# A change to a kernel

A Trainium2 kernel in Tile for eight cores. Each change is traced through the code before it is run; then its result is given, and at the end why.

## The inputs

From the reference program:

~~~python
D_MODEL = 2048
BATCH = 1
SEQ = 256
DEPTH = 2
RMS_EPS = 1e-6
GLA_WIDTH = D_MODEL // 2
GLA_HEADS = 4
GLA_KEY_WIDTH = GLA_WIDTH // 2
GLA_DK = GLA_KEY_WIDTH // GLA_HEADS
GLA_DV = GLA_WIDTH // GLA_HEADS
GLA_GATE_RANK = 16
GLA_GATE_TAU = 16.0
GLA_CHUNK = 64
GLA_SPLITS = (GLA_KEY_WIDTH, GLA_KEY_WIDTH, GLA_WIDTH, GLA_WIDTH, GLA_GATE_RANK)
GLA_COLS = sum(GLA_SPLITS)
RWKV_WIDTH = D_MODEL - GLA_WIDTH
RWKV_HEAD = 64
RWKV_HEADS = RWKV_WIDTH // RWKV_HEAD
RWKV_DECAY_LORA = max(32, int(round(1.8 * RWKV_WIDTH ** 0.5 / 32)) * 32)
RWKV_AAA_LORA = max(32, int(round(1.8 * RWKV_WIDTH ** 0.5 / 32)) * 32)
RWKV_GATE_LORA = max(32, int(round(0.6 * RWKV_WIDTH ** 0.8 / 32)) * 32)
RWKV_SPLITS = (RWKV_WIDTH, RWKV_WIDTH, RWKV_WIDTH, RWKV_DECAY_LORA, RWKV_AAA_LORA, RWKV_GATE_LORA)
RWKV_COLS = sum(RWKV_SPLITS)
RWKV_LN_EPS = RWKV_HEAD * 1e-5
MIX_IN_COLS = GLA_COLS + RWKV_COLS
MOBA_HEADS = 16
MOBA_HD = D_MODEL // MOBA_HEADS
MOBA_BLOCK = 256
~~~

The reference program's inputs, by name, type and shape, before any split over the cores:

~~~text
x: bfloat16 [1, 256, 2048]
norm_mix: bfloat16 [2, 2048]
norm_ffn: bfloat16 [2, 2048]
norm_final: bfloat16 [2048]
mix_in_w: bfloat16 [1, 2048, 6448]
gla_gate_w2: bfloat16 [1, 16, 512]
gla_gate_b: bfloat16 [1, 512]
gla_norm: bfloat16 [1, 256]
rwkv_mu: bfloat16 [1, 3360]
rwkv_w0: bfloat16 [1, 1024]
rwkv_w2: bfloat16 [1, 64, 1024]
rwkv_a0: bfloat16 [1, 1024]
rwkv_a2: bfloat16 [1, 64, 1024]
rwkv_g2: bfloat16 [1, 160, 1024]
rwkv_k_k: bfloat16 [1, 1024]
rwkv_k_a: bfloat16 [1, 1024]
rwkv_r_k: bfloat16 [1, 16, 64]
rwkv_ln_w: bfloat16 [1, 1024]
rwkv_ln_b: bfloat16 [1, 1024]
mix_out_w: bfloat16 [1, 2048, 2048]
attn_qkv_w: bfloat16 [1, 2048, 6144]
attn_out_w: bfloat16 [1, 2048, 2048]
ffn_gate_w: bfloat16 [2, 2048, 5632]
ffn_up_w: bfloat16 [2, 2048, 5632]
ffn_down_w: bfloat16 [2, 5632, 2048]
~~~

## The kernel

This version passes the check below. Parts that the changes do not touch are left out, as marked.

~~~python
import math
import numpy as np
from concourse import mybir
import concourse.bass as bass
AX = ("core_a", "core_b", "hbm")
BF = mybir.dt.bfloat16
F32 = mybir.dt.float32
U16 = mybir.dt.uint16
I32 = mybir.dt.int32
ACT = mybir.ActivationFunctionType
OP = mybir.AluOpType
XY = mybir.AxisListType
PE = mybir.EngineType.PE
ORD = {PE, mybir.EngineType.DVE, mybir.EngineType.Activation}
G8 = [list(range(8))]
KAPPA = -0.6065306597126334
K2 = 0.5 * KAPPA
SYNC = mybir.DependencyInfo(mybir.DependencyClass.Sync, mybir.DependencyReason.DATA)
NOSYNC = mybir.DependencyInfo(mybir.DependencyClass.NoSync, mybir.DependencyReason.DATA)
def input_shard_spec():
    col = (None, None, AX)
    return {
        "mix_in_w": col, "mix_out_w": col, "attn_out_w": col,
        "ffn_gate_w": col, "ffn_up_w": col, "ffn_down_w": (None, AX, None),
        "norm_ffn": (None, AX), "norm_final": (AX,),
        "rwkv_w0": (None, AX), "rwkv_a0": (None, AX), "rwkv_k_k": (None, AX), "rwkv_k_a": (None, AX),
        "rwkv_ln_w": (None, AX), "rwkv_ln_b": (None, AX), "rwkv_r_k": (None, AX, None),
        "rwkv_w2": col, "rwkv_a2": col, "rwkv_g2": col,
        "gla_gate_w2": (None, None, ("core_a", "core_b")), "gla_gate_b": (None, ("core_a", "core_b")),
        "gla_norm": (None, "hbm"),
    }
EARLY = ("dl", "twa", "sqk", "th", "km", "rn", "kn", "am", "E2", "fk", "sg")
MERGE = ("n2", "d20", "d21", "d30", "d31", "dl00", "dl01", "dl10", "dl11", "X00", "X01", "X10", "X11")
def const_tables():
# ... lines 35 to 39 left out
    def blk(b):
        return (i[:, None] // b == i[None, :] // b).astype(np.float32)
# ... lines 42 to 47 left out
    cb = np.concatenate(cols + [hm, ones, ones], 1)
    t = i[:, None]
    s = np.arange(256)[None, :]
    D = (s - (t + 128)).astype(np.float32)
    M = np.where(D <= 0, 0.0, -1e30).astype(np.float32)
# ... lines 53 to 58 left out
C_M4, C_B8, C_LEV, C_B64, C_HM, C_ONE = 0, 512, 640, 1152, 1280, 1282
def kernel(tc, ins, outs):
# ... lines 61 to 67 left out
    pid = nc.partition_id()
    V, S, T, GP = nc.vector, nc.scalar, nc.tensor, nc.gpsimd
    dma = nc.sync.dma_start
    NCB = cb_np.shape[1]
    with tc.sbuf_pool(name="wp", bufs=1) as wp, tc.sbuf_pool(name="sb", bufs=1) as sb, \
# ... lines 73 to 76 left out
        def ov(h, region, shape, dt, name):
            n = int(np.prod(shape[1:])) * (4 if dt == F32 else 2)
            o = bump.get((h, region), 6688 if region == "m" else 0)
            bump[(h, region)] = o + (n + 31) // 32 * 32
            return (mx0, mx1)[h].tile(shape, dt, name=name, offset=o)
        later_tiles = {}
        def lt(h, shape, dt, name):
            if (h, name) not in later_tiles:
                later_tiles[(h, name)] = ov(h, "l", shape, dt, f"{name}_l{h}")
            return later_tiles[(h, name)]
        def pt(name, bank):
            return psp.tile([128, 512], F32, name=name, tag=f"{bank}_{half[0]}")
        def ptb(name, bank):
            return psp.tile([128, 8, 128], BF, name=name, tag=f"{bank}_{half[0]}")
        def mm(out, lhsT, rhs, start=True, stop=True):
            return T.matmul(out, lhsT, rhs, start=start, stop=stop)
        def rsqrt_mean(y, ss, n, eps, nm):
            t = sb.tile([128, 2], F32, name="nt_" + nm)
            V.tensor_scalar(t[:, 0:1], ss, 0.5 / n, 0.5 * eps, OP.mult, OP.add)
            V.tensor_scalar(y.bitcast(I32), t[:, 0:1].bitcast(I32), -0.5, 1597463007.0 - 2.0 ** 22, OP.mult, OP.add)
            for _ in range(2):
                V.scalar_tensor_tensor(t[:, 1:2], y, t[:, 0:1], y, OP.mult, OP.mult)
                V.scalar_tensor_tensor(y, t[:, 1:2], 1.5, y, OP.subtract, OP.mult)
        g2 = nc.gpsimd.dma_start
        idt = sb.tile([128, 128], BF, name="idt")
        pr0 = sb.tile([16, 128], BF, name="pr0")
        x_sb = [sb.tile([128, 2048], BF, name=f"x_sb{h}", tag=f"t1{h}") for h in range(2)]
        wm = wp.tile([128, 16, 806], BF, name="wm", tag="w_a")
        def ld_wm(a, b):
            dma(out=wm[:, a:b, :], in_=ins["mix_in_w"][0, a * 128:b * 128, :].rearrange("(k p) c -> p k c", p=128))
        q2 = nc.scalar.dma_start
        pr = sb.tile([12, 128], BF, name="pr")
# ... lines 109 to 119 left out
        ident = idt[:]
        lw2 = sb.tile([128, 5, 128], BF, name="lw2")
        V.memset(lw2[:], 0.0)
        for r_, nm in ((6, "rwkv_w0"), (7, "rwkv_a0"), (8, "rwkv_k_k"), (9, "rwkv_k_a"), (11, "gla_gate_b")):
# ... lines 124 to 128 left out
        cb = sb.tile([128, NCB], BF, name="cb")
# ... lines 130 to 132 left out
        pr2 = sb.tile([6, 128], BF, name="pr2")
        dma(out=pr2[0:2, :], in_=ins["norm_mix"][1, bass.ds(pid * 256, 256)].rearrange("(k p) -> k p", p=128))
        dma(out=pr2[2:6, :], in_=ins["norm_ffn"][:, :].rearrange("l (k p) -> (l k) p", p=128))
        fb = sb.tile([128, 640], BF, name="fb")
# ... lines 137 to 140 left out
        def wdma(out, in_, gate=None):
            i = dma(out=out, in_=in_)
            if gate:
                tc.add_manual_dep(i.ins, pins[gate].ins.name, SYNC, reason="gate")
            if len(flight) >= 3:
                tc.add_manual_dep(i.ins, flight[-3].ins.name, SYNC, reason="throttle")
            elif flight_gate:
                tc.add_manual_dep(i.ins, flight_gate[0].ins.name, SYNC, reason="gate")
            flight.append(i)
        flight_gate = []
        wmo = wp.tile([128, 16, 256], BF, name="wmo", tag="w_o")
        wg, wu, wd = [None, None], [None, None], [None, None]
        def load_mo():
            for c in range(4):
                wdma(wmo[:, 4 * c:4 * c + 4, :], ins["mix_out_w"][0, c * 512:(c + 1) * 512, :].rearrange("(k p) c -> p k c", p=128))
        def load_gu(l):
            wg[l] = [wp.tile([128, 2, 704], BF, name=f"wg{l}{c}", tag=f"w_g{c}") for c in range(8)]
            wu[l] = [wp.tile([128, 2, 704], BF, name=f"wu{l}{c}", tag=f"w_u{c}") for c in range(8)]
            for c in range(8):
                wdma(wg[l][c][:], ins["ffn_gate_w"][l, c * 256:(c + 1) * 256, :].rearrange("(k p) c -> p k c", p=128))
                wdma(wu[l][c][:], ins["ffn_up_w"][l, c * 256:(c + 1) * 256, :].rearrange("(k p) c -> p k c", p=128))
        def load_dn(l):
            wd[l] = wp.tile([128, 6, 2048], BF, name=f"wd{l}", tag="w_a")
            for k in range(5):
                wdma(wd[l][:, k, :], ins["ffn_down_w"][l, k * 128:(k + 1) * 128, :], "qk1" if l and k == 0 else None)
            wdma(wd[l][0:64, 5, :], ins["ffn_down_w"][l, 640:704, :])
# ... lines 167 to 170 left out
        pb0 = sb.tile([128, 16], BF, name="pb0")
        V.tensor_copy(pb0[:], p0[:, 0, 0:16])
        hres = [sb.tile([128, 2, 128], F32, name=f"hres{h}") for h in range(2)]
        Pgb = wp.tile([128, 2, 8, 806], BF, name="Pgb", tag="w_p")
        Pg = [Pgb[:, h, :, :] for h in range(2)]
        xgb = sb.tile([128, 2, 16, 128], BF, name="xgb", tag="t2")
        pps, sss, pk_ = {}, {}, {}
        def x_tr(h, c):
            half[0] = h
            p = ptb(f"xt{h}{c}", f"c{c}")
            for k in range(8):
                T.transpose(p[:, k, :], x_sb[h][:, (8 * c + k) * 128:(8 * c + k + 1) * 128], ident)
            for a in (0, 4):
                k = 8 * c + a
                V.tensor_tensor(xgb[:, h, k:k + 4, :], p[:, a:a + 4, :], pb0[:, k:k + 4].unsqueeze(2).to_broadcast([128, 4, 128]), OP.mult)
        def x_ss(h):
            ss = sss[h] = sb.tile([128, 2], F32, name=f"ssx{h}")
            sq = (mx0, mx1)[h].tile([128, 2048], BF, name=f"sqx{h}", offset=2048)
            S.activation(sq[:], x_sb[h][:], ACT.Square, accum_out=ss[:, 0:1])
            rsqrt_mean(ss[:, 1:2], ss[:, 0:1], 2048, 1e-6, f"x{h}")
            half[0] = h
            pps[h] = [pt(f"pp{h}{j}", "bg"[j]) for j in range(2)]
        def proj_k(h, k):
            for j in range(2):
                i = mm(pps[h][j][:, 0:403], xgb[:, h, k, :], wm[:, k, j * 403:(j + 1) * 403], k == 0, k == 15)
                if j == 0:
                    pk_[h, k] = i
        def proj_send(h):
            ss, pp = sss[h], pps[h]
            po = (mx0, mx1)[h].tile([128, 806], BF, name=f"po{h}", offset=6144)
            S.activation(po[:, 0:403], pp[0][:, 0:403], ACT.Copy, scale=ss[:, 1:2])
            i = V.tensor_scalar(po[:, 403:806], pp[1][:, 0:403], ss[:, 1:2], None, OP.mult)
            if h == 0:
                flight_gate.append(i)
            with tc.collective(replica_groups=G8, shared_outs=[Pg[h]], sems=1, stream=f"s{h}") as cc:
                i = cc.remote_dma_broadcast_einops(Pg[h], po[:], remote_sem=cc.sems[0], repeat="R p f -> S p R f")
                cc.wait_inc(cc.sems[0], i, acquire=[Pg[h]])
        def own_x(h):
            half[0] = h
            p = ptb(f"xr{h}", "g")
            for c in range(2):
                T.transpose(p[:, c, :], x_sb[h][:, bass.ds(pid * 256 + c * 128, 128)], ident)
            S.copy(hres[h][:], p[:, 0:2, :])
            if h == 0:
                T.transpose(p[:, 2, 0:6], pr2[:, :], ident[0:6, 0:6])
                V.tensor_copy(pf[:, 0:5], p[:, 2, 0:5])
                V.tensor_copy(pf[:, 17:18], p[:, 2, 5:6])
        x_ss(0)
        x_ss(1)
        with tc.manual_schedule(engines={PE}):
# ... lines 221 to 241 left out
        pf = sb.tile([128, 28], F32, name="pf")
# ... lines 243 to 252 left out
        gc16 = sb.tile([128, 2], F32, name="gc16")
        V.memset(gc16[:, 0:1], -1.0 / 16)
        V.memset(gc16[:, 1:2], 1.0 / 16)
        rkb = sb.tile([128, 2], BF, name="rkb")
        V.tensor_scalar(rkb[:], cb[:, C_HM:C_HM + 2], pf[:, 15:16], None, OP.mult)
        ones_t = sb.tile([128, 128], F32, name="ones_t")
        V.memset(ones_t[:], 1.0)
        ones_f = ones_t[:]
        m4 = cb[:, C_M4:C_M4 + 512].bitcast(U16)
        m8 = cb[:, C_B8:C_B8 + 128].bitcast(U16)
        minc = cb[:, C_M4 + 128:C_M4 + 256].bitcast(U16)
        one_b = cb[:, C_ONE:C_ONE + 1]
        stA = {}
        trw = [sb.tile([128, 6, 132], BF, name=f"trw{h}") for h in range(2)]
        V.memset(trw[0][:, :, 0:1], 0.0)
        attm_ = [sb.tile([128, 128], BF, name=f"attm{h}") for h in range(2)]
        sc4_ = [[sb.tile([128, 4, 128], BF, name=f"sc4{h}{j}") for j in range(2)] for h in range(2)]
        nd1_ = [sb.tile([128, 2, 128], BF, name=f"nd1{h}") for h in range(2)]
        CS_ = [sb.tile([128, 129], F32, name=f"CS{h}") for h in range(2)]
        for h in range(2):
# ... lines 273 to 276 left out
            V.memset(CS_[h][:, 0:1], 0.0)
        lns, tanhs, pins, later = {}, {}, {}, []
        def mixer(h, oT):
            half[0] = h
            P = Pg[h].rearrange("p r f -> p (r f)")
            attm, sc4, nd1, CS = attm_[h], sc4_[h], nd1_[h], CS_[h]
            def w(shape, dt, nm):
                reg = "e" if nm in EARLY else "t" if nm in MERGE else "m"
                return ov(h, reg, shape, dt, f"{nm}_{h}")
            def after(pin, i):
                if h == 1:
                    tc.add_manual_dep(i.ins, pins[pin].ins.name, NOSYNC, reason="order")
            def before(k, i):
                if h == 0:
                    tc.add_manual_dep(pk_[1, k].ins, i.ins.name, NOSYNC, reason="order")
            def tanh(out, in_, **kw):
                i = S.activation(out, in_, ACT.Tanh, **kw)
                if h == 1:
                    for l in lns[0]:
                        tc.add_manual_dep(i.ins, l.ins.name, NOSYNC, reason="act table")
                tanhs.setdefault(h, []).append(i)
            def ln(out, in_, **kw):
                i = S.activation(out, in_, ACT.Ln, **kw)
                tc.add_manual_dep(i.ins, lnset.ins.name, NOSYNC, reason="act table")
                lns.setdefault(h, []).append(i)
            hd = pid // 2
            pr_ = ptb(f"prw{h}", "b")
            i = T.transpose(pr_[:, 3, :], P[:, 6160:6288], ident)
            if h == 1:
                tc.add_manual_dep(i.ins, pins["sc0"].ins.name, NOSYNC, reason="order")
            T.transpose(pr_[:, 4, :], P[:, 6288:6416], ident)
            T.transpose(pr_[:, 5, :], P[:, 6320:6448], ident)
            for j in range(3):
                before(7, T.transpose(pr_[:, j, :], P[:, bass.ds(pid * 128 + 3088 + 1024 * j, 128)], ident))
            tr = trw[h]
            if h == 1:
                V.tensor_copy(tr[:, :, 0:1], trw[0][:, :, 128:129])
            V.tensor_copy(tr[:, 3:6, 1:129], pr_[:, 3:6, :])
            S.copy(tr[:, 0:3, 1:129], pr_[:, 0:3, :])
            pg = ptb(f"pgla{h}", "g")
            T.transpose(pg[0:16, 2, :], P[:, 3072:3088], ident)
            T.transpose(pg[:, 0, :], P[:, bass.ds(hd * 128, 128)], ident)
            before(8, T.transpose(pg[:, 1, :], P[:, bass.ds(hd * 128 + 512, 128)], ident))
            lr = w([128, 6, 128], BF, "lr")
            dl = w([128, 6, 128], BF, "dl")
            V.tensor_tensor(dl[:, 3:6, :], tr[:, 3:6, 0:128], tr[:, 3:6, 1:129], OP.subtract)
            def shift(j):
                V.scalar_tensor_tensor(lr[:, j, :], dl[:, j, :], pf[:, 5 + j:6 + j], tr[:, j, 1:129], OP.mult, OP.add)
            shift(3)
            twa = w([128, 128], BF, "twa")
            tanh(twa[:], lr[:, 3, :])
            pwa = pt(f"pwa{h}", "c0")
            before(9, mm(pwa[:, 128:256], lw2[:, 1, :], lr[:, 3, :]))
            before(10, mm(pwa[:, 0:128], lw2[:, 0, :], twa[:]))
            V.tensor_tensor(dl[:, 0:3, :], tr[:, 0:3, 0:128], tr[:, 0:3, 1:129], OP.subtract)
            shift(1)
            th = w([128, 2, 128], F32, "th")
            tanh(th[:, 0, :], pwa[:, 0:128], scale=0.5, bias=pf[:, 18:19])
            tanh(th[:, 1, :], pwa[:, 128:256], scale=0.5, bias=pf[:, 19:20])
            sqk = w([128, 128], BF, "sqk")
            S.activation(sqk[:], lr[:, 1, :], ACT.Square, scale=pf[:, 13:14])
            pk = pt(f"pk{h}", "c1")
            before(12, mm(pk[:, 0:128], cb[:, C_B64:C_B64 + 128], sqk[:]))
            shift(0)
            V.tensor_tensor_scan(CS[:, 1:129], ones_f, th[:, 0, :], 0.0, OP.add, OP.add)
            km = w([128, 2], F32, "km")
            V.tensor_scalar(km[:], pf[:, 23:25], CS[:, 64:65], None, OP.mult)
            rn = w([128, 128], F32, "rn")
            V.tensor_scalar(rn[:], pk[:, 0:128], 1e-24, None, OP.max)
            shift(4)
            shift(5)
            for j in (2,):
                m_ = pf[:, 5 + j:6 + j]
                GP.tensor_scalar(lr[:, j, :], dl[:, j, :], m_, None, OP.mult)
                GP.tensor_tensor(lr[:, j, :], lr[:, j, :], tr[:, j, 1:129], OP.add)
            sg = w([128, 2, 128], F32, "sg")
            sgb = w([128, 2, 128], BF, "sgb")
            tanh(sg[:], lr[:, 4:6, :], scale=0.5)
            og = P[:, bass.ds(pid * 128 + 2048, 128)]
            gq = w([128, 128], F32, "gq")
            tanh(gq[:], og, scale=0.5)
            gl = w([16, 128], BF, "gl")
            V.tensor_copy(gl[:], pg[0:16, 2, :])
            qk_ = w([128, 2, 128], BF, "qkT")
            S.copy(qk_[:], pg[:, 0:2, :])
            pz = pt(f"pz{h}", "g")
            before(12, mm(pz[:, 0:128], lw2[0:16, 4, :], gl[:]))
            az = w([128, 128], F32, "az")
            S.activation(az[:], pz[:, 0:128], ACT.Abs, bias=pf[:, 16:17])
            S.activation(az[:], az[:], ACT.Exp, scale=-1.0)
            la = w([128, 128], F32, "la")
            V.tensor_scalar(la[:], pz[:, 0:128], pf[:, 16:17], 0.0, OP.add, OP.min)
            lnset = S.preload_act_table_set("natural_log_exp_and_others")
            for t_ in tanhs[h]:
                tc.add_manual_dep(lnset.ins, t_.ins.name, NOSYNC, reason="act table")
            ln(rn[:], rn[:], scale=2.0 ** 20)
            S.activation(rn[:], rn[:], ACT.Exp, scale=-0.5, bias=pf[:, 22:23])
            E1 = w([128, 129], F32, "E1")
            E2 = w([128, 128], F32, "E2")
            S.activation(E1[:], CS[:], ACT.Exp, scale=K2, bias=km[:, 0:1])
            S.activation(E2[:], CS[:, 1:129], ACT.Exp, scale=-K2, bias=km[:, 1:2])
            ln(az[:], az[:], bias=1.0)
            fk = w([128, 128], F32, "fk")
            S.activation(fk[:], th[:, 1, :], ACT.Identity, scale=pf[:, 20:21], bias=pf[:, 21:22])
            V.tensor_tensor(fk[:], fk[:], lr[:, 1, :], OP.mult)
            am = w([128, 128], F32, "am")
            S.activation(am[:], th[:, 1, :], ACT.Identity, scale=-0.5, bias=pf[:, 25:26])
            kn = w([128, 128], F32, "kn")
            V.scalar_tensor_tensor(kn[:], lr[:, 1, :], pf[:, 13:14], rn[:], OP.mult, OP.mult)
            V.tensor_tensor(am[:], am[:], kn[:], OP.mult)
            rk = w([128, 2, 128], BF, "rk")
            bt = w([128, 128], BF, "bt")
            kt = w([128, 128], BF, "kt")
            V.tensor_tensor(rk[:, 0, :], kn[:], E1[:, 0:128], OP.mult)
            V.tensor_tensor(bt[:], am[:], E2[:], OP.mult)
            V.tensor_tensor(rk[:, 1, :], lr[:, 0, :], E1[:, 1:129], OP.mult)
            V.tensor_tensor(kt[:], fk[:], E2[:], OP.mult)
            rkk = w([128, 128], BF, "rkk")
            GP.tensor_tensor(rkk[:], lr[:, 0, :], fk[:], OP.mult)
            psc = [pt(f"psc{h}{j}", f"c{j}") for j in range(2)]
            for j in range(2):
                q = slice(64 * j, 64 * j + 64)
                mm(psc[j][:, 256:512], bt[q, :], rk[q, :, :])
            for j in range(2):
                V.copy_predicated(nd1[:, j, :], m8, psc[j][:, 256:384])
            for j in range(2):
                q = slice(64 * j, 64 * j + 64)
                pins[f"sc{h}"] = mm(psc[j][:, 0:256], kt[q, :], rk[q, :, :])
            pn = ptb(f"pn{h}", "b")
            for j in range(2):
                T.transpose(pn[:, j, :], nd1[:, j, :], ident)
            nd0 = w([128, 2, 128], BF, "nd0")
            S.copy(nd0[:], pn[:, 0:2, :])
            p1 = w([128, 2, 2, 128], BF, "p1")
            after("oT0", GP.tensor_tensor(p1[:, :, 1, :], nd1[:], ident.unsqueeze(1).to_broadcast([128, 2, 128]), OP.add))
            V.tensor_tensor(p1[:, :, 0, :], nd0[:], ident.unsqueeze(1).to_broadcast([128, 2, 128]), OP.add)
            S.activation(sgb[:], sg[:], ACT.Identity, scale=0.5, bias=pf[:, 26:27])
            for j in range(2):
                V.copy_predicated(sc4[j][:].rearrange("p a t -> p (a t)"), m4, psc[j][:])
            lv = w([128, 2, 4, 128], BF, "lv")
            for j in range(2):
                i = GP.tensor_tensor(lv[:, j, :, :], sc4[j][:, 2, :].unsqueeze(1).to_broadcast([128, 4, 128]),
                                 cb[:, C_LEV:C_LEV + 512].rearrange("p (l t) -> p l t", l=4), OP.mult)
                after("oT0", i)
            def evac(j, dst, src):
                if h == 0 and j == 1:
                    V.tensor_copy(dst, src)
                else:
                    S.copy(dst, src)
            pa = pt(f"pa{h}", "b")
            pav = pa[:].rearrange("p (j a t) -> p j a t", j=2, a=2)
            for j in range(2):
                mm(pav[:, j, 0, :], nd1[:, j, :], nd0[:, j, :])
                mm(pav[:, j, 1, :], nd0[:, j, :], nd1[:, j, :])
            n2 = w([128, 2, 2, 128], BF, "n2")
            S.copy(n2[:], pav[:])
            def grow(name, j, d, parts, extra=None):
                p = pt(name, f"c{j}")
                v = p[:, 0:384].rearrange("p (a t) -> p a t", a=3)
                with tc.manual_schedule(engines={PE}):
                    mm(v[:, 0:2, :], ident, d, True, False)
                    for a_ in range(2):
                        mm(v[:, a_, :], parts[a_][0], parts[a_][1], False, a_ == 1)
                    if extra:
                        mm(v[:, 2, :], extra[0], extra[1])
                return v
            ds = []
            for j in range(2):
                v = grow(f"pb{h}{j}", j, p1[:, j], ((n2[:, j, 1, :], p1[:, j, 0, :]), (p1[:, j, 0, :], n2[:, j, 1, :])),
                         (n2[:, j, 0, :], n2[:, j, 1, :]))
                d = w([128, 3, 128], BF, f"d2{j}")
# ... lines 448 to 464 left out
            def solve_rhs():
                s0 = None
                if h == 1:
                    s0 = w([128, 128], BF, "s0")
                    em = w([128, 1], F32, "em")
                    S.activation(em[:], CS[:, 64:65], ACT.Exp, scale=K2)
                    V.tensor_scalar(s0[:], stA["rw"][:], em[:], None, OP.mult)
                prh = pt(f"prh{h}", "g")
                with tc.manual_schedule(engines={PE}):
                    if h == 1:
                        mm(prh[:, 0:128], rk[:, 0, :], s0[:], True, False)
                    for j in range(2):
                        v_ = slice(64 * j, 64 * j + 64)
                        mm(prh[:, v_], sc4[j][:, 0, :], vt[:, 0, v_], h == 0, h == 0 or j == 1)
                rhs = w([128, 128], BF, "rhs")
                S.copy(rhs[:], prh[:, 0:128])
                return s0, rhs
            if h == 0:
                s0, rhs = solve_rhs()
            pG = pt(f"pG{h}", "g")
            mm(pG[:, 0:128], sgb[:, 0, :], lw2[:, 2, :], True, False)
            mm(pG[:, 0:128], sgb[:, 1, :], lw2[:, 3, :], False, True)
            mm(pG[:, 128:130], rkk[:], rkb[:])
            bon = w([128, 130], F32, "bon")
            S.copy(bon[:], pG[:, 0:130])
            BB = w([128, 128], F32, "BB")
            LG = w([128, 128], F32, "LG")
            for j in range(2):
                v_ = slice(64 * j, 64 * j + 64)
                V.scalar_tensor_tensor(BB[:, v_], vt[:, 0, v_], bon[:, 128 + j:129 + j], fb[:, 128 + 64 * j:192 + 64 * j], OP.mult, OP.add)
            after("oT0", GP.tensor_tensor(BB[:], BB[:], bon[:, 0:128], OP.mult))
            after("oT0", GP.tensor_tensor(LG[:], fb[:, 0:128], bon[:, 0:128], OP.mult))
            for l in range(4):
                for j in range(2):
                    d = ds[j]
                    px = pt(f"px{h}{l}{j}", f"c{j}")
                    i = mm(px[:, 0:128], lv[:, j, l, :], d[:, 0, :])
                    if h == 1 and l == 0:
                        tc.add_manual_dep(i.ins, pins["op0"].ins.name, NOSYNC, reason="order")
                    if h == 1 and l == 1:
                        later.append(i)
                    X = w([128, 128], BF, f"X{l % 2}{j}")
                    evac(j, X[:], px[:, 0:128])
                    dn = w([128, 2, 128], BF, f"dl{l % 2}{j}")
                    if l < 3:
                        v = grow(f"py{h}{l}{j}", j, d[:, 0:2, :], ((d[:, 1, :], X[:]), (X[:], d[:, 1, :])))
                        evac(j, dn[:], v[:, 0:2, :])
                    else:
                        py = pt(f"py{h}{l}{j}", f"c{j}")
                        with tc.manual_schedule(engines={PE}):
                            mm(py[:, 0:128], ident, d[:, 1, :], True, False)
                            mm(py[:, 0:128], X[:], d[:, 1, :], False, True)
                        evac(j, dn[:, 1, :], py[:, 0:128])
                    ds[j] = dn
            if h == 1:
                s0, rhs = solve_rhs()
            pu = pt(f"pu{h}", "b")
            for j in range(2):
                v_ = slice(64 * j, 64 * j + 64)
                mm(pu[:, v_], ds[j][:, 1, :], rhs[:, v_])
            U = w([128, 128], BF, "U")
            S.copy(U[:], pu[:, 0:128])
            pY = pt(f"pY{h}", "c0")
            with tc.manual_schedule(engines={PE}):
                if h == 1:
                    mm(pY[:, 0:128], rk[:, 1, :], s0[:], True, False)
                    for j in range(2):
                        v_ = slice(64 * j, 64 * j + 64)
                        mm(pY[:, v_], sc4[j][:, 1, :], vt[:, 0, v_], False, False)
                    for j in range(2):
                        v_ = slice(64 * j, 64 * j + 64)
                        mm(pY[:, v_], sc4[j][:, 3, :], U[:, v_], False, j == 1)
                else:
                    for j in range(2):
                        v_ = slice(64 * j, 64 * j + 64)
                        mm(pY[:, v_], sc4[j][:, 1, :], vt[:, 0, v_], True, False)
                        mm(pY[:, v_], sc4[j][:, 3, :], U[:, v_], False, True)
            st = w([128, 2, 6], F32, "st")
            mv = w([128, 2, 2], F32, "mv")
            rs = w([128, 2], F32, "rs")
            yn = w([128, 128], F32, "yn")
            oc = w([128, 2, 128], BF, "oc")
# ... lines 547 to 549 left out
            for j in range(2):
                V.bn_aggr(mv[:, j, :], st[:, j, :])
            for j in range(2):
                v_ = slice(64 * j, 64 * j + 64)
                V.scalar_tensor_tensor(yn[:, v_], pY[:, v_], mv[:, j, 0:1], LG[:, v_], OP.subtract, OP.mult)
            i = S.activation(rs[:], mv[:, :, 1], ACT.Ln, bias=pf[:, 27:28])
            tc.add_manual_dep(i.ins, lnset.ins.name, NOSYNC, reason="act table")
            S.activation(rs[:], rs[:], ACT.Exp, scale=-0.5)
            for j in range(2):
                v_ = slice(64 * j, 64 * j + 64)
                lasty = V.scalar_tensor_tensor(oc[:, 1, v_], yn[:, v_], rs[:, j:j + 1], BB[:, v_], OP.mult, OP.add)
            if h == 0:
                pS = pt("pS", "c1")
                with tc.manual_schedule(engines={PE}):
                    mm(pS[:, 0:128], vt[:, 1, :], vt[:, 0, :], True, False)
                    mm(pS[:, 0:128], vt[:, 2, :], U[:], False, True)
                srw = sb.tile([128, 128], F32, name="srw")
                V.scalar_tensor_tensor(srw[:], pS[:, 0:128], E1[:, 128:129], cb[:, C_B64:C_B64 + 128], OP.mult, OP.mult)
                stA["rw"] = srw
            GP.tensor_scalar(gq[:], gq[:], 0.5, 0.5, OP.mult, OP.add)
            GP.tensor_tensor(gq[:], gq[:], og, OP.mult)
            GP.tensor_tensor(gq[:], gq[:], fb[:, 256:384], OP.mult)
            V.tensor_tensor(la[:], la[:], az[:], OP.subtract)
            gc = w([128, 128], F32, "gc")
            V.tensor_tensor_scan(gc[:], ones_f, la[:], 0.0, OP.mult, OP.add)
            gm = w([128, 2], F32, "gm")
            V.tensor_scalar(gm[:], gc16[:], gc[:, 63:64], None, OP.mult)
            gE = w([128, 2, 128], F32, "gE")
            S.activation(gE[:, 0, :], gc[:], ACT.Exp, scale=1.0 / 16, bias=gm[:, 0:1])
            S.activation(gE[:, 1, :], gc[:], ACT.Exp, scale=-1.0 / 16, bias=gm[:, 1:2])
            qt = w([128, 128], BF, "qt")
            ktl = w([128, 128], BF, "ktl")
# ... lines 582 to 592 left out
                V.tensor_scalar(gs0[:], stA["gl"][:], gem[:], None, OP.mult)
# ... lines 594 to 606 left out
            if h == 0:
# ... lines 608 to 615 left out
                sgl = sb.tile([128, 256], F32, name="sgl")
# ... lines 617 to 619 left out
            for c in range(2):
                i = T.transpose(pot[:, c, :], oc[:, c, :], ident)
                tc.add_manual_dep(i.ins, lasty.ins.name, NOSYNC, reason="order")
            pins[f"oT{h}"] = S.copy(oT[:], pot[:, 0:2, :])
        bias = sb.tile([128, 2, 256], F32, name="bias")
        def make_bias():
            cf = lt(0, [128, 512], F32, "cf")
            slo = sb.tile([128, 2], F32, name="slo")
            g2(out=cf[:], in_=cf_d[:, 0:512])
            g2(out=slo[:], in_=sl_d[bass.ds(pid, 1), :].to_broadcast([128, 2]))
            g2(out=fb[:, 384:640], in_=ins["norm_final"][:].unsqueeze(0).to_broadcast([128, 256]))
            for j in range(2):
                i = V.scalar_tensor_tensor(bias[:, j, :], cf[:, 0:256], slo[:, j:j + 1], cf[:, 256:512], OP.mult, OP.add)
                tc.add_manual_dep(i.ins, pins["ff00"].ins.name, NOSYNC, reason="order")
        def gather(h, dst, src):
            with tc.collective(replica_groups=G8, shared_outs=[dst], sems=1, stream=f"s{h}") as cc:
                i = cc.remote_dma_broadcast_einops(dst, src, remote_sem=cc.sems[0], repeat="R p f -> S p R f")
                cc.wait_inc(cc.sems[0], i, acquire=[dst])
        def a2a(h, dst, src):
            with tc.collective(replica_groups=G8, shared_outs=[dst], sems=1, stream=f"s{h}") as cc:
                i = cc.remote_dma_broadcast_einops(dst, src, remote_sem=cc.sems[0], rearrange="R p S f -> S p R f")
                cc.wait_inc(cc.sems[0], i, acquire=[dst])
        oTt = [sb.tile([128, 2, 128], BF, name=f"oT{h}") for h in range(2)]
        oAllb = sb.tile([128, 2, 8, 256], BF, name="oAllb", tag="t2")
        oAll = [oAllb[:, h, :, :] for h in range(2)]
        pay = [sb.tile([128, 258], BF, name=f"pay{h}") for h in range(2)]
        hAll = [lt(h, [128, 8, 258], BF, "hAll") for h in range(2)]
        zrt = [sb.tile([128, 8, 256], BF, name=f"zr{h}", tag=f"t1{h}") for h in range(2)]
# ... lines 648 to 650 left out
        def hi_lo(h, ss):
            V.tensor_copy(pay[h][:, 256:257], ss)
            V.tensor_tensor(pay[h][:, 257:258], ss, pay[h][:, 256:257], OP.subtract)
        def gcols(stage):
            return ((2, 3), (0, 1), (4, 17))[stage]
        phs = {}
        def sqs(h, stage):
            half[0] = h
            sqh = lt(h, [128, 256], BF, "sqh")
            g = gcols(stage)
            S.activation(sqh[:].rearrange("p (c t) -> p c t", c=2), hres[h][:], ACT.Square)
            for c in range(2):
                V.tensor_scalar(pay[h][:, c * 128:(c + 1) * 128], hres[h][:, c, :], pf[:, g[c]:g[c] + 1], None, OP.mult)
        def pss(h):
            half[0] = h
            sqh = lt(h, [128, 256], BF, "sqh")
            p = pt(f"pss{h}", "b")
            for c in range(2):
                mm(p[:, 0:1], sqh[:, c * 128:(c + 1) * 128], one_b, c == 0, c == 1)
            hi_lo(h, p[:, 0:1])
            gather(h, hAll[h][:], pay[h][:])
        def og(h):
            gather(h, oAll[h], oTt[h][:].rearrange("p c t -> p (c t)"))
        def op(h, wo, mixer_order):
            half[0] = h
            ps_ = [pt(f"pop{h}{c}", f"c{c}") for c in range(2)]
            with tc.manual_schedule(engines={PE}):
                for c in range(2):
                    for n in range(16):
                        R, cc_ = n // 2, n % 2
                        kt_ = cc_ * 8 + R if mixer_order else 2 * R + cc_
                        pins[f"op{h}"] = mm(ps_[c][:, 0:128], wo[:, kt_, c * 128:(c + 1) * 128], oAll[h][:, R, cc_ * 128:(cc_ + 1) * 128], n == 0, n == 15)
            for c in range(2):
                V.tensor_tensor(hres[h][:, c, :], ps_[c][:, 0:128], hres[h][:, c, :], OP.add)
        def rstd(h):
            half[0] = h
            r = sb.tile([128, 4], F32, name=f"r{h}")
            V.reduce_sum(r[:, 0:1], hAll[h][:, :, 256:258], axis=XY.XY)
            rsqrt_mean(r[:, 1:2], r[:, 0:1], 2048, 1e-6, f"r{h}")
            return r
        fst, rs_ = {}, {}
        def rst(h, f):
            r = rs_[h] = rstd(h)
            if f:
                V.tensor_scalar(r[:, 2:3], r[:, 1:2], 0.5, None, OP.mult)
                V.tensor_tensor(r[:, 3:4], r[:, 2:3], r[:, 1:2], OP.mult)
# ... lines 697 to 709 left out
        def silu(h, j):
            act = lt(h, [128, 704], BF, "act")
            sgt = lt(h, [128, 704], F32, "sgt")
            r = rs_[h]
            pgt, pup = fst[h]
            js = slice(j * 384, 384 + j * 320)
            nj = 384 - 64 * j
            S.activation(sgt[:, js], pgt[:, 0:nj], ACT.Tanh, scale=r[:, 2:3])
            V.scalar_tensor_tensor(sgt[:, js], sgt[:, js], 1.0, pgt[:, 0:nj], OP.add, OP.mult)
            V.scalar_tensor_tensor(act[:, js], pup[:, 0:nj], r[:, 3:4], sgt[:, js], OP.mult, OP.mult)
# ... lines 720 to 766 left out
        kT = sb.tile([128, 2, 256], BF, name="kT")
        vT = [sb.tile([128, 256], BF, name=f"vT{h}") for h in range(2)]
# ... lines 769 to 786 left out
        def pqt(h):
            half[0] = h
            qk = lt(h, [128, 512], BF, "qk")
            pq = ptb(f"pqT{h}", "b")
            for j in range(4):
                T.transpose(pq[:, j, :], qk[:, j * 128:(j + 1) * 128], ident)
            qT = lt(h, [128, 2, 128], BF, "qT")
            S.copy(qT[:], pq[:, 0:2, :])
            V.tensor_copy(kT[:, :, h * 128:(h + 1) * 128], pq[:, 2:4, :])
# ... lines 796 to 808 left out
        def soft(h):
            nk = 128 * (h + 1)
            lg, mx = lt(h, [128, 2, 256], F32, "lg"), lt(h, [128, 2], F32, "mx")
            pe_ = lt(h, [128, 2, 256], BF, "pe_")
            sm = lt(h, [128, 2], F32, "sm")
            for j in range(2):
                S.activation(pe_[:, j, 0:nk], lg[:, j, 0:nk], ACT.Exp, bias=mx[:, j:j + 1], accum_out=sm[:, j:j + 1])
            V.reciprocal(sm[:], sm[:])
            dg = lt(h, [128, 2, 128], BF, "dg")
            for j in range(2):
                V.tensor_scalar(dg[:, j, :], ident, sm[:, j:j + 1], None, OP.mult)
        def ppt(h):
            half[0] = h
            pe_ = lt(h, [128, 2, 256], BF, "pe_")
            dg = lt(h, [128, 2, 128], BF, "dg")
            pp_ = pt(f"ppt{h}", "b")[:].rearrange("p (a t) -> p a t", a=4)
            n = 0
            for j in range(2):
                for b in range(h + 1):
                    mm(pp_[:, n, :], pe_[:, j, b * 128:(b + 1) * 128], dg[:, j, :])
                    n += 1
            pT = lt(h, [128, 4, 128], BF, "pT")
            V.tensor_copy(pT[:, 0:n, :], pp_[:, 0:n, :])
        def poa(h):
            half[0] = h
            pT = lt(h, [128, 4, 128], BF, "pT")
            po = pt(f"poa{h}", "c0")
            n = 0
            with tc.manual_schedule(engines={PE}):
                for j in range(2):
                    for b in range(h + 1):
                        mm(po[:, j * 128:(j + 1) * 128], vT[b][:, j * 128:(j + 1) * 128], pT[:, n, :], b == 0, b == h)
                        n += 1
            S.copy(oTt[h][:], po[:, 0:256].rearrange("p (c t) -> p c t", c=2))
            og(h)
        hts = {}
        def fin1(h):
            half[0] = h
            hf = lt(h, [128, 256], F32, "hf")
            V.tensor_tensor(hf[:], phs[h][:, 0:256], hts[h][:].rearrange("p c t -> p (c t)"), OP.add)
            sqf = lt(h, [128, 256], BF, "sqh")
            ssf = sb.tile([128, 1], F32, name=f"ssf{h}")
            S.activation(sqf[:], hf[:], ACT.Square, accum_out=ssf[:])
            V.tensor_tensor(pay[h][:, 0:256], hf[:], fb[:, 384:640], OP.mult)
            hi_lo(h, ssf[:])
            gather(h, hAll[h][:], pay[h][:])
        def fin2(h):
            r = rstd(h)
            o = osb_
            def v(a, b):
                return o[:, h, a * 256:b * 256].rearrange("p (r f) -> p r f", r=b - a)
            S.activation(v(0, 3), hAll[h][:, 0:3, 0:256], ACT.Copy, scale=r[:, 1:2])
            V.tensor_scalar(v(3, 8), hAll[h][:, 3:8, 0:256], r[:, 1:2], None, OP.mult)
            nc.scalar.dma_start(out=outs[0][0, h * 128:(h + 1) * 128, 0:768], in_=o[:, h, 0:768])
            dma(out=outs[0][0, h * 128:(h + 1) * 128, 768:2048], in_=o[:, h, 768:2048])
        def res_tok(h):
            half[0] = h
            idf_t = lt(h, [128, 128], F32, "idf")
            V.tensor_copy(idf_t[:], ident)
            idf = idf_t[:]
            p = pt(f"prt{h}", "g")
            hb = lt(h, [128, 2, 128], F32, "htok")
            for c in range(2):
                T.transpose(p[:, c * 128:(c + 1) * 128], hres[h][:, c, :], idf)
            V.tensor_copy(hb[:], p[:, 0:256].rearrange("p (c t) -> p c t", c=2))
            hts[h] = hb
# ... lines 875 to 881 left out
        wqkv = wp.tile([128, 16, 3, 256], BF, name="wqkv", tag="w_p")
# ... lines 883 to 888 left out
        for i in later:
            tc.add_manual_dep(i.ins, pins["ff00"].ins.name, NOSYNC, reason="order")
# ... lines 891 to 893 left out
        with tc.manual_schedule(engines=ORD):
            silu(0, 1)
            op(1, wmo, True)
            wao = wp.tile([128, 16, 256], BF, name="wao", tag="w_o")
# ... lines 898 to 962 left out
            osb_ = sb.tile([128, 2, 2048], BF, name="o_sb", tag="t2")
# ... lines 964 to 992 left out
~~~

## The check

Each version is built for the chip and then run in the instruction-level simulator with its race detector on. The run must end, and the outputs must be finite and agree with the reference within bounds. A version can fail by a data race, a semaphore race, a deadlock, NaN or inf, wrong values, a read of memory that it has not written, or a refusal by the build. The simulator fills memory that was never written with NaN and refuses most reads of bytes that still belong to an earlier tile. Tile gives a tile its slot at its first write; tiles of one tag take their slots in the order in which the code first writes them, while other ready work may be reordered; a deadlock over slots is found when the kernel is built.

## Change 1, to the kernel above

~~~diff
--- before.py
+++ after.py
@@ -319,80 +319,79 @@
             before(8, T.transpose(pg[:, 1, :], P[:, bass.ds(hd * 128 + 512, 128)], ident))
             lr = w([128, 6, 128], BF, "lr")
             dl = w([128, 6, 128], BF, "dl")
-            V.tensor_tensor(dl[:, 3:6, :], tr[:, 3:6, 0:128], tr[:, 3:6, 1:129], OP.subtract)
+            twa = w([128, 128], BF, "twa")
+            th = w([128, 2, 128], F32, "th")
+            sqk = w([128, 128], BF, "sqk")
+            km = w([128, 2], F32, "km")
+            rn = w([128, 128], F32, "rn")
+            kn = w([128, 128], F32, "kn")
+            am = w([128, 128], F32, "am")
+            sg = w([128, 2, 128], F32, "sg")
+            sgb = w([128, 2, 128], BF, "sgb")
+            E1 = w([128, 129], F32, "E1")
+            E2 = w([128, 128], F32, "E2")
+            fk = w([128, 128], F32, "fk")
+            gq = w([128, 128], F32, "gq")
+            gl = w([16, 128], BF, "gl")
+            qk_ = w([128, 2, 128], BF, "qkT")
+            az = w([128, 128], F32, "az")
+            la = w([128, 128], F32, "la")
+            rk = w([128, 2, 128], BF, "rk")
+            bt = w([128, 128], BF, "bt")
+            kt = w([128, 128], BF, "kt")
+            pwa = pt(f"pwa{h}", "c0")
+            pk = pt(f"pk{h}", "c1")
+            pz = pt(f"pz{h}", "g")
+            og = P[:, bass.ds(pid * 128 + 2048, 128)]
             def shift(j):
                 V.scalar_tensor_tensor(lr[:, j, :], dl[:, j, :], pf[:, 5 + j:6 + j], tr[:, j, 1:129], OP.mult, OP.add)
-            shift(3)
-            twa = w([128, 128], BF, "twa")
-            tanh(twa[:], lr[:, 3, :])
-            pwa = pt(f"pwa{h}", "c0")
-            before(9, mm(pwa[:, 128:256], lw2[:, 1, :], lr[:, 3, :]))
-            before(10, mm(pwa[:, 0:128], lw2[:, 0, :], twa[:]))
-            V.tensor_tensor(dl[:, 0:3, :], tr[:, 0:3, 0:128], tr[:, 0:3, 1:129], OP.subtract)
-            shift(1)
-            th = w([128, 2, 128], F32, "th")
-            tanh(th[:, 0, :], pwa[:, 0:128], scale=0.5, bias=pf[:, 18:19])
-            tanh(th[:, 1, :], pwa[:, 128:256], scale=0.5, bias=pf[:, 19:20])
-            sqk = w([128, 128], BF, "sqk")
-            S.activation(sqk[:], lr[:, 1, :], ACT.Square, scale=pf[:, 13:14])
-            pk = pt(f"pk{h}", "c1")
-            before(12, mm(pk[:, 0:128], cb[:, C_B64:C_B64 + 128], sqk[:]))
-            shift(0)
-            V.tensor_tensor_scan(CS[:, 1:129], ones_f, th[:, 0, :], 0.0, OP.add, OP.add)
-            km = w([128, 2], F32, "km")
-            V.tensor_scalar(km[:], pf[:, 23:25], CS[:, 64:65], None, OP.mult)
-            rn = w([128, 128], F32, "rn")
-            V.tensor_scalar(rn[:], pk[:, 0:128], 1e-24, None, OP.max)
-            shift(4)
-            shift(5)
-            for j in (2,):
-                m_ = pf[:, 5 + j:6 + j]
-                GP.tensor_scalar(lr[:, j, :], dl[:, j, :], m_, None, OP.mult)
-                GP.tensor_tensor(lr[:, j, :], lr[:, j, :], tr[:, j, 1:129], OP.add)
-            sg = w([128, 2, 128], F32, "sg")
-            sgb = w([128, 2, 128], BF, "sgb")
-            tanh(sg[:], lr[:, 4:6, :], scale=0.5)
-            og = P[:, bass.ds(pid * 128 + 2048, 128)]
-            gq = w([128, 128], F32, "gq")
-            tanh(gq[:], og, scale=0.5)
-            gl = w([16, 128], BF, "gl")
-            V.tensor_copy(gl[:], pg[0:16, 2, :])
-            qk_ = w([128, 2, 128], BF, "qkT")
-            S.copy(qk_[:], pg[:, 0:2, :])
-            pz = pt(f"pz{h}", "g")
-            before(12, mm(pz[:, 0:128], lw2[0:16, 4, :], gl[:]))
-            az = w([128, 128], F32, "az")
+            with tc.manual_schedule(engines={mybir.EngineType.DVE, mybir.EngineType.Activation} if h == 0 else {mybir.EngineType.SP}):
+                V.tensor_tensor(dl[:, 3:6, :], tr[:, 3:6, 0:128], tr[:, 3:6, 1:129], OP.subtract)
+                shift(3)
+                tanh(twa[:], lr[:, 3, :])
+                before(9, mm(pwa[:, 128:256], lw2[:, 1, :], lr[:, 3, :]))
+                before(10, mm(pwa[:, 0:128], lw2[:, 0, :], twa[:]))
+                V.tensor_tensor(dl[:, 0:3, :], tr[:, 0:3, 0:128], tr[:, 0:3, 1:129], OP.subtract)
+                shift(1)
+                tanh(th[:, 0, :], pwa[:, 0:128], scale=0.5, bias=pf[:, 18:19])
+                S.activation(sqk[:], lr[:, 1, :], ACT.Square, scale=pf[:, 13:14])
+                before(12, mm(pk[:, 0:128], cb[:, C_B64:C_B64 + 128], sqk[:]))
+                tanh(th[:, 1, :], pwa[:, 128:256], scale=0.5, bias=pf[:, 19:20])
+                V.tensor_copy(gl[:], pg[0:16, 2, :])
+                mm(pz[:, 0:128], lw2[0:16, 4, :], gl[:])
+                V.tensor_tensor_scan(CS[:, 1:129], ones_f, th[:, 0, :], 0.0, OP.add, OP.add)
+                V.tensor_scalar(km[:], pf[:, 23:25], CS[:, 64:65], None, OP.mult)
+                V.tensor_scalar(kn[:], pk[:, 0:128], 1e-24, 0.5, OP.max, OP.mult)
+                V.tensor_scalar(rn[:].bitcast(I32), kn[:].bitcast(I32), -0.5, 1597463007.0 - 2.0 ** 22, OP.mult, OP.add)
+                S.activation(E1[:], CS[:], ACT.Exp, scale=K2, bias=km[:, 0:1])
+                S.activation(E2[:], CS[:, 1:129], ACT.Exp, scale=-K2, bias=km[:, 1:2])
+                S.activation(fk[:], th[:, 1, :], ACT.Identity, scale=pf[:, 20:21], bias=pf[:, 21:22])
+                for n_ in range(2):
+                    V.tensor_tensor(am[:], rn[:], rn[:], OP.mult)
+                    V.tensor_tensor(am[:], am[:], kn[:], OP.mult)
+                    V.scalar_tensor_tensor(rn[:], am[:], 1.5, rn[:], OP.subtract, OP.mult)
+                S.activation(am[:], th[:, 1, :], ACT.Identity, scale=-0.5, bias=pf[:, 25:26])
+                V.scalar_tensor_tensor(kn[:], lr[:, 1, :], pf[:, 13:14], rn[:], OP.mult, OP.mult)
+                V.tensor_tensor(rk[:, 0, :], kn[:], E1[:, 0:128], OP.mult)
+                V.tensor_tensor(am[:], am[:], kn[:], OP.mult)
+                V.tensor_tensor(bt[:], am[:], E2[:], OP.mult)
+                shift(4)
+                shift(5)
+                tanh(sg[:], lr[:, 4:6, :], scale=0.5)
+                tanh(gq[:], og, scale=0.5)
+                shift(0)
+                V.tensor_tensor(rk[:, 1, :], lr[:, 0, :], E1[:, 1:129], OP.mult)
+                V.tensor_tensor(fk[:], fk[:], lr[:, 1, :], OP.mult)
+                V.tensor_tensor(kt[:], fk[:], E2[:], OP.mult)
+                S.copy(qk_[:], pg[:, 0:2, :])
             S.activation(az[:], pz[:, 0:128], ACT.Abs, bias=pf[:, 16:17])
             S.activation(az[:], az[:], ACT.Exp, scale=-1.0)
-            la = w([128, 128], F32, "la")
             V.tensor_scalar(la[:], pz[:, 0:128], pf[:, 16:17], 0.0, OP.add, OP.min)
             lnset = S.preload_act_table_set("natural_log_exp_and_others")
             for t_ in tanhs[h]:
                 tc.add_manual_dep(lnset.ins, t_.ins.name, NOSYNC, reason="act table")
-            ln(rn[:], rn[:], scale=2.0 ** 20)
-            S.activation(rn[:], rn[:], ACT.Exp, scale=-0.5, bias=pf[:, 22:23])
-            E1 = w([128, 129], F32, "E1")
-            E2 = w([128, 128], F32, "E2")
-            S.activation(E1[:], CS[:], ACT.Exp, scale=K2, bias=km[:, 0:1])
-            S.activation(E2[:], CS[:, 1:129], ACT.Exp, scale=-K2, bias=km[:, 1:2])
             ln(az[:], az[:], bias=1.0)
-            fk = w([128, 128], F32, "fk")
-            S.activation(fk[:], th[:, 1, :], ACT.Identity, scale=pf[:, 20:21], bias=pf[:, 21:22])
-            V.tensor_tensor(fk[:], fk[:], lr[:, 1, :], OP.mult)
-            am = w([128, 128], F32, "am")
-            S.activation(am[:], th[:, 1, :], ACT.Identity, scale=-0.5, bias=pf[:, 25:26])
-            kn = w([128, 128], F32, "kn")
-            V.scalar_tensor_tensor(kn[:], lr[:, 1, :], pf[:, 13:14], rn[:], OP.mult, OP.mult)
-            V.tensor_tensor(am[:], am[:], kn[:], OP.mult)
-            rk = w([128, 2, 128], BF, "rk")
-            bt = w([128, 128], BF, "bt")
-            kt = w([128, 128], BF, "kt")
-            V.tensor_tensor(rk[:, 0, :], kn[:], E1[:, 0:128], OP.mult)
-            V.tensor_tensor(bt[:], am[:], E2[:], OP.mult)
-            V.tensor_tensor(rk[:, 1, :], lr[:, 0, :], E1[:, 1:129], OP.mult)
-            V.tensor_tensor(kt[:], fk[:], E2[:], OP.mult)
             rkk = w([128, 128], BF, "rkk")
-            GP.tensor_tensor(rkk[:], lr[:, 0, :], fk[:], OP.mult)
             psc = [pt(f"psc{h}{j}", f"c{j}") for j in range(2)]
             for j in range(2):
                 q = slice(64 * j, 64 * j + 64)
@@ -402,13 +401,21 @@
             for j in range(2):
                 q = slice(64 * j, 64 * j + 64)
                 pins[f"sc{h}"] = mm(psc[j][:, 0:256], kt[q, :], rk[q, :, :])
+            m_ = pf[:, 7:8]
+            i = GP.tensor_scalar(lr[:, 2, :], dl[:, 2, :], m_, None, OP.mult)
+            if h == 0:
+                tc.add_manual_dep(i.ins, pins["sc0"].ins.name, NOSYNC, reason="order")
+            GP.tensor_tensor(lr[:, 2, :], lr[:, 2, :], tr[:, 2, 1:129], OP.add)
+            i = GP.tensor_tensor(rkk[:], lr[:, 0, :], fk[:], OP.mult)
+            if h == 0:
+                tc.add_manual_dep(i.ins, pins["sc0"].ins.name, NOSYNC, reason="order")
             pn = ptb(f"pn{h}", "b")
             for j in range(2):
                 T.transpose(pn[:, j, :], nd1[:, j, :], ident)
             nd0 = w([128, 2, 128], BF, "nd0")
             S.copy(nd0[:], pn[:, 0:2, :])
             p1 = w([128, 2, 2, 128], BF, "p1")
-            after("oT0", GP.tensor_tensor(p1[:, :, 1, :], nd1[:], ident.unsqueeze(1).to_broadcast([128, 2, 128]), OP.add))
+            V.tensor_tensor(p1[:, :, 1, :], nd1[:], ident.unsqueeze(1).to_broadcast([128, 2, 128]), OP.add)
             V.tensor_tensor(p1[:, :, 0, :], nd0[:], ident.unsqueeze(1).to_broadcast([128, 2, 128]), OP.add)
             S.activation(sgb[:], sg[:], ACT.Identity, scale=0.5, bias=pf[:, 26:27])
             for j in range(2):
@@ -417,7 +424,7 @@
             for j in range(2):
                 i = GP.tensor_tensor(lv[:, j, :, :], sc4[j][:, 2, :].unsqueeze(1).to_broadcast([128, 4, 128]),
                                  cb[:, C_LEV:C_LEV + 512].rearrange("p (l t) -> p l t", l=4), OP.mult)
-                after("oT0", i)
+                after("op0", i)
             def evac(j, dst, src):
                 if h == 0 and j == 1:
                     V.tensor_copy(dst, src)
@@ -492,8 +499,8 @@
             for j in range(2):
                 v_ = slice(64 * j, 64 * j + 64)
                 V.scalar_tensor_tensor(BB[:, v_], vt[:, 0, v_], bon[:, 128 + j:129 + j], fb[:, 128 + 64 * j:192 + 64 * j], OP.mult, OP.add)
-            after("oT0", GP.tensor_tensor(BB[:], BB[:], bon[:, 0:128], OP.mult))
-            after("oT0", GP.tensor_tensor(LG[:], fb[:, 0:128], bon[:, 0:128], OP.mult))
+            after("op0", GP.tensor_tensor(BB[:], BB[:], bon[:, 0:128], OP.mult))
+            after("op0", GP.tensor_tensor(LG[:], fb[:, 0:128], bon[:, 0:128], OP.mult))
             for l in range(4):
                 for j in range(2):
                     d = ds[j]
@@ -552,9 +559,13 @@
             for j in range(2):
                 v_ = slice(64 * j, 64 * j + 64)
                 V.scalar_tensor_tensor(yn[:, v_], pY[:, v_], mv[:, j, 0:1], LG[:, v_], OP.subtract, OP.mult)
-            i = S.activation(rs[:], mv[:, :, 1], ACT.Ln, bias=pf[:, 27:28])
-            tc.add_manual_dep(i.ins, lnset.ins.name, NOSYNC, reason="act table")
-            S.activation(rs[:], rs[:], ACT.Exp, scale=-0.5)
+            rv = w([128, 2, 2], F32, "rv")
+            V.tensor_scalar(rv[:, 0, :], mv[:, :, 1], 0.5, 32e-5, OP.mult, OP.add)
+            V.tensor_scalar(rs[:].bitcast(I32), rv[:, 0, :].bitcast(I32), -0.5, 1597463007.0 - 2.0 ** 22, OP.mult, OP.add)
+            for n_ in range(2):
+                V.tensor_tensor(rv[:, 1, :], rs[:], rs[:], OP.mult)
+                V.tensor_tensor(rv[:, 1, :], rv[:, 1, :], rv[:, 0, :], OP.mult)
+                V.scalar_tensor_tensor(rs[:], rv[:, 1, :], 1.5, rs[:], OP.subtract, OP.mult)
             for j in range(2):
                 v_ = slice(64 * j, 64 * j + 64)
                 lasty = V.scalar_tensor_tensor(oc[:, 1, v_], yn[:, v_], rs[:, j:j + 1], BB[:, v_], OP.mult, OP.add)
~~~

### Trace

1. Hunks in order.
 - Hunk one hoists `w(...)` and `pt(...)` calls. It puts the front half of `mixer` in `manual_schedule` over DVE and ACT for h = 0, or over SP for h = 1. The `Ln`/`Exp` reciprocal root on `rn` becomes an integer seed with two Newton steps, using `kn` and `am` as scratch. `mm(pz...)` moves ahead of `S.copy(qk_...)` and loses `before(12, ...)`.
 - Hunk two moves the GpSimd work on `lr[:, 2, :]` and `rkk` behind `sc0`, and moves one half of `p1` to VectorE.
 - Hunks three and four change `after("oT0")` to `after("op0")` for `lv`, `BB` and `LG`.
 - Hunk five replaces `Ln`/`Exp` on `rs` with the same Newton form and adds `rv`, [128,2,2] F32.

2. Overlay offsets. `ov` bumps at the `w` call, so hoisting renumbers the early region. In the new order:
 - dl 0–1536, twa –1792, th –2816, sqk –3072, km –3104
 - rn –3616, kn –4128, am –4640, sg –5664, E2 –6176, fk –6688

 The end equals the base of region "m", `6688 if region == "m"`, so nothing early reaches into `lr` at 6688. The same eleven names were used before, so only positions moved. Region "m" gains 32 bytes for `rv`; the pool's limit lies in left-out lines, and the growth is small.

3. Could a merge tile now take bytes still needed by an early tile? `n2` (0–1024) is the first merge tile and covers `dl`. The last read of `dl` is `GP.tensor_scalar(lr[:, 2, :], dl[:, 2, :]...)`, which now comes later but still stands before `S.copy(n2[:], pav[:])`. `fk` is last read by the moved `rkk`, and `sg` by the `sgb` activation. Both stand before `n2`. Each overlapping first write waits on a release that no later-traced reader holds up, so this closes.

4. `po0` occupies 6144–7756 and now meets E2, fk and lr; `sqx0` covers 2048–6144. Both have their last uses traced ahead of `mixer(0)`, so the first writes of E2 and fk wait only on earlier work.

5. PSUM tag `g_0`. `pg = ptb(f"pgla{h}", "g")` and `pz = pt(f"pz{h}", "g")` share a tag. The hoisted `pt` call alone takes no slot. `mm(pz[:, 0:128], ...)` is now traced before `S.copy(qk_[:], pg[:, 0:2, :])`, the last reader of `pg`. With c0, c1, b and g in two halves there are eight tags, and PSUM has eight banks, so one slot per tag is likely; the pool line is left out. Does pz then wait in a circle? Its first write waits for the release of `pg`, and so for the qk_ copy, which ends the ACT order of the block.

6. What the ACT order needs before that copy:
 - twa from `lr[:, 3]`
 - th[0] and th[1] from the two pwa matmuls
 - sqk from lr[1]
 - E1 and E2 from CS and km
 - fk and am from th
 - sg from lr[4:6]
 - gq from P

 On DVE, kn reads pk and gl reads pg. No line in the block reads pz; its first reader is `S.activation(az[:], pz...)` after the block. PE is not in the block's engine set, and the PE work that ACT needs (pr_, pg, pwa, pk) is all traced before `mm(pz)`. The wait therefore points only forward to an instruction that needs nothing from pz.

7. Had `before(12, ...)` stayed on pz, `pk_[1, 12]` would wait for qk_. The edge is gone. The remaining edges in the block make `pk_[1, 9]`, `[1, 10]` and `[1, 12]` wait on pwa and pk. Their inputs are twa, lr[3] and sqk, from half 0 only, and nothing printed among them reads pps[1]. No cycle appears.

8. Is the traced order of DVE and ACT in the block consistent with its data? First trip: the dl subtract, shift(3), tanh twa, the matmuls, dl[0:3], shift(1), tanh th[0], Square. Middle: CS scan after th[0], km, then E1 after km. The last `am` Newton write precedes the ACT Identity write to `am`, which precedes `am*kn`. End: shift(0) before `rk[:, 1, :]`, then `fk*lr[1]` before kt. Every producer precedes its consumer. Tile derives the cross-engine waits from tile accesses, including the write-after-read on `am`.

9. Values of rn. kn = 0.5·max(pk, 1e-24). The seed is -0.5·bits + 1597463007 − 2^22, and halving the argument lowers its bits by 2^23, which the 2^22 cancels. Each step gives (0.5·x·y² − 1.5)·y, so the sign flips; two steps restore plus. At the floor kn = 5e-25, y is about 1e12 and y² about 1e24, with no overflow. `rsqrt_mean` uses the same constants. The Trainium skill's Vector page says integer operands are converted to fp32, exact only below 2^24; the seed loses low bits, which Newton absorbs. kn is overwritten only after its last scratch read.

10. rs: 0.5·var + 32e-5 is half of var + 64e-5, and RWKV_LN_EPS = 64·1e-5. The old bias pf[:, 27] was set in left-out lines; the reference value agrees. rv[:, 0, :] is written before it is read, and rv[:, 1, :] is written before its use. Both are F32 in SBUF.

11. Activation tables. The Exp for E1 and E2 now runs among tanh calls. The Trainium skill's ScalarE page lists exp and tanh together in `exp_and_others`, and says a back-end pass loads a set before any activation that needs it. `lns[0]` still holds `ln(az)`, so h = 1's loop has an entry. `ln` is called only after `lnset` is bound.

12. GpSimd edges. `pins["sc0"]` is set in the loop just above its new uses. `pins["op0"]` is already read in `mixer(1)` at l = 0, so the key should be there, though lv reads it slightly earlier in the same call. Ordering lv after op0 delays h = 1's `px` matmuls, and those at l = 0 already follow op0. BB and LG feed only h = 1's tail. op0 reads oAll[0] and wmo, neither fed by h = 1.

13. Operands. `p1[:, :, 1, :]` on VectorE reads SBUF bf16. GpSimd touches lr, dl, tr, fk and rkk, none in PSUM. VectorE reads at most one PSUM tensor in kn and in the gl copy. For h = 1 the block names SP and holds no SP instruction, so it orders nothing.

14. Weighing. No certain fault was found. The riskiest new access is `mm(pz...)` traced ahead of the last read of `pg` in the same bank. It closes because `S.copy(qk_[:], pg[:, 0:2, :])` depends on nothing from pz and az is read only after the block. What remains is a scheduling deadlock around that slot or the left-out ordered blocks. The forecast is a pass.

Verdict before the run: it passes the check (chance of passing: 77 in 100).

### Result

The version deadlocked.

~~~text
concourse.bass_interp.DeadlockException: Deadlock detected!
Tile py031_706 (needed by I-709, InstMatmult from kernel.py::92) is waiting for a slot of tag 'c1_0' of pool 'ps' (bufs=1); all of that tag's slots are held by px031_701.
Tile pY0_718 (needed by I-721, InstMatmult from kernel.py::92) is waiting for a slot of tag 'c0_0' of pool 'ps' (bufs=1); all of that tag's slots are held by py030_694.
Tile dl10_0_693 (needed by I-700, InstTensorCopy from kernel.py::432) is waiting for a slot of tag 'offset=8448 bytes=512 bufs=1 align_bytes=32' of pool 'mx0' (bufs=1); live tiles on the bytes of that tag's free slots: E1_0_445.
Tile X11_0_703 (needed by I-704, InstTensorCopy from kernel.py::430) is waiting for a slot of tag 'offset=8960 bytes=256 bufs=1 align_bytes=32' of pool 'mx0' (bufs=1); live tiles on the bytes of that tag's free slots: E1_0_445.
Tile wqkv_1244 (needed by I-1245, InstDMACopy from kernel.py::142) is waiting for a slot of tag 'w_p' of pool 'wp' (bufs=1); all of that tag's slots are held by Pgb_167.
If the tiles on a line above must be live at the same time, raise bufs= for their tag or give some of them another tag.
If tiles on the same bytes must be live at the same time, give one of them other bytes, for example with offset= or a larger ring window.
Core 0, ins I-710, InstMatmult from kernel.py::92 deadlocked waiting for instruction I-704, InstTensorCopy from kernel.py::430 to complete in instruction I-710
Core 0, ins I-710, InstMatmult from kernel.py::92 deadlocked waiting for instruction I-709, InstMatmult from kernel.py::92 to start in instruction I-710
Core 0, ins I-712, InstTensorCopy from kernel.py::430 deadlocked waiting for instruction I-710, InstMatmult from kernel.py::92 to complete in instruction I-712
Core 0, ins I-714, InstMatmult from kernel.py::92 deadlocked waiting for instruction I-700, InstTensorCopy from kernel.py::432 to complete in instruction I-714
[cut]
~~~

## Trying a fix

The lines on `dl10_0_693` (8448, 512 bytes) and `X11_0_703` (8960, 256 bytes) name live tile `E1_0_445`. Each level's `w` call bumps the merge region anew: n2, d20 and d21 end at 2560, d30 and d31 likely at 3584, and four levels of 1536 end at 9728. Region "m" starts at 6688: lr to 8224, sgb to 8736. The hoisted `E1 = w(...)` comes next, 8736–9280, under level 3. For h = 0 its last read is in `srw`, which needs pS, then U, pu and the level-3 `ds`: a circle. Before, gq, gl, qkT, az and la preceded E1, putting it at 11040. A repair must keep E1 above 9728; allocating it after la restores the whole order lr to kt, for both halves.

~~~diff
--- before.py
+++ after.py
@@ -329,5 +329,4 @@
             sg = w([128, 2, 128], F32, "sg")
             sgb = w([128, 2, 128], BF, "sgb")
-            E1 = w([128, 129], F32, "E1")
             E2 = w([128, 128], F32, "E2")
             fk = w([128, 128], F32, "fk")
@@ -337,4 +336,5 @@
             az = w([128, 128], F32, "az")
             la = w([128, 128], F32, "la")
+            E1 = w([128, 129], F32, "E1")
             rk = w([128, 2, 128], BF, "rk")
             bt = w([128, 128], BF, "bt")
~~~

E1 moves to 11040–11584, clear of the merge tiles, so `dl10` and `X11` no longer wait for the read in `srw`. gq, gl and qkT return to 8736–10016, where the passing kernel had them; their readers belong to the GLA side and need no level-3 tile. The space total stays that of change 1, 32 bytes above the old one. The h = 1 edges to op0 and the ordered blocks in left-out lines were not reached and could hide a second fault. A pass is likely. Chance of passing: 82 in 100.

The patched version passed the check.

The run confirms that moving one allocation call removes the circle; the order of instructions in change 1 stays, and the patched version was not run on a chip. The patch cures the fault and gives up nothing of the change. "A repair must keep E1 above 9728" is too strong: by the printed reads of `E1`, copying its column 128 to a tile elsewhere before the merge, and reading the copy in `srw`, should also do; that was not run. That the readers of `gq` and `qkT` need no level-3 tile rests partly on left-out lines.

## Why change 1 failed

The deciding rule, from the overlay's behaviour and the message, is that the first write of a tile placed by offset waits for the last use of the tiles written earlier on its bytes. It is fatal when that last use needs the new tile. No edge guarded `E1` before the change: only the place of its `w` call, after `la`, kept it clear of the merge tiles.

On a chip. The build stops while the instructions are being ordered, so no program exists and nothing reaches a chip.

The trace in hindsight. Step 2 summed the early region correctly to 6688, but of region "m" it noted only that it "gains 32 bytes for `rv`" and did not place the reordered "m" tiles. Step 3 then let `n2` stand for all merge tiles and closed with "Each overlapping first write waits on a release that no later-traced reader holds up". That is false for `E1`.

The printed code showed it: `f"X{l % 2}{j}"` repeats names, yet `ov` always advances `bump`, and the loop makes 4 trips. `d[:, 0:2, :]` at l = 0 gives each of `d30` and `d31` likely at least 512 bytes, which is enough to put l = 3 on `E1`. The read `E1[:, 128:129]` in `srw` is also printed, and it is traced after the merge. Step 14 ranked the `pz` bank as the riskiest access and missed this one. The patched version leaves that bank's new order as it was, and passed.

To carry over. When a change moves allocation calls in an overlay that bumps offsets, lay out every region to its end, counting loop trips that allocate again under the same name. For each overlap, check that the last reader of the old tile does not depend on the new one.
